# A change to a kernel

A Trainium2 kernel in raw Bass. Each change is traced through the code before it is run; then its result is given, and at the end why.

## The inputs

From the reference program:

~~~python
D_MODEL = 1024
BATCH = 1
SEQ = 256
DEPTH = 2
HEAD_DIM = 64
ATT_HEADS = D_MODEL // HEAD_DIM
ATT_WIDTH = ATT_HEADS * HEAD_DIM
ROT_DIM = HEAD_DIM // 4
ROPE_THETA = 500000.0
DILATED_PATTERNS = ((128, 1), (512, 4), (2048, 16))
MAX_REACH = 2048
Q_BLOCK = 128
SSM_WIDTH = D_MODEL // 2
SSM_GROUP = 16
SSM_GROUPS = SSM_WIDTH // SSM_GROUP
SSM_STATE = 64
POOL_WIDTH = 2 * D_MODEL
POOL_WINDOWS = (2, 4, 8, 16)
POOL_GROUP = POOL_WIDTH // len(POOL_WINDOWS)
EVEN_IN = 4 * ATT_WIDTH + 2 * SSM_WIDTH
EVEN_OUT = ATT_WIDTH + SSM_WIDTH
ODD_IN = 2 * POOL_WIDTH
N_EVEN = (DEPTH + 1) // 2
N_ODD = DEPTH // 2
RMS_EPS = 1e-6
RET_HEAD_DIM = 128
RET_WIDTH = D_MODEL // 2
RET_HEADS = RET_WIDTH // RET_HEAD_DIM
HGRN_HEAD_DIM = 128
HGRN_WIDTH = D_MODEL - RET_WIDTH
HGRN_HEADS = HGRN_WIDTH // HGRN_HEAD_DIM
MIX_WIDTH = RET_WIDTH + HGRN_WIDTH
IN_WIDTHS = [RET_WIDTH] * 4 + [HGRN_WIDTH] * 5
IN_COLS = sum(IN_WIDTHS)
RET_CHUNK = 128
HGRN_CHUNK = 64
ROPE_BASE = 10000.0
def setup_inputs(seed=0):
    out = dict(first_inputs(seed))
    for name, value in second_inputs(seed + 1).items():
        if name != "x":
            out[name + "_2"] = value
    return out
def setup_inputs(seed=0):
    import zlib
    import numpy as np
    out = dict(_drawn_inputs(seed))
    spreads = {}
    factors = {'ssm_a_re': 8.0,
     'ssm_glu_b': 5.917,
     'norm1_g_2': 2.822,
     'ret_norm_g_2': 6.363,
     'hgrn_norm_g_2': 6.573,
     'lower_bounds_2': 8.0,
     'norm2_g_2': 4.292,
     'final_norm_g_2': 2.832}
    for name, (base, spread) in spreads.items():
        noise = np.random.default_rng([zlib.crc32(name.encode()), seed]).standard_normal(out[name].shape)
        drawn = base * np.exp(spread * noise) if base else spread * noise
        out[name] = __import__('jax').numpy.asarray(drawn.astype(out[name].dtype))
    for name, factor in factors.items():
        out[name] = (out[name] * factor).astype(out[name].dtype)
    return out
~~~

## The kernel

This version passes the check below. Parts that the changes do not touch are left out, as marked.

~~~python
from contextlib import ExitStack
import math
from itertools import product
import numpy as np
import concourse.bass as bass
from concourse import mybir
F32 = mybir.dt.float32
F32R = mybir.dt.float32r
U8 = mybir.dt.uint8
ALU = mybir.AluOpType
ACT = mybir.ActivationFunctionType
X = mybir.AxisListType.X
P = 128
S = 256
D = 1024
NT = S // P
DC = D // P
# ... lines 18 to 21 left out
SL = 4
SB = S // SL
WINDOWS = (2, 4, 8, 16)
POOL_W = 2048
RH, RD = 4, 128
LEVELS = 8
NE, CAP, FF = 16, 32, 1024
EPS = 1e-6
RING = 6
EXTRA, EXTRA_AT = 4, 3584
# ... lines 32 to 59 left out
NCON = _at
def constants():
    con = np.zeros((P, NCON), np.float32)
    put = lambda name, a: con.__setitem__((slice(None), slice(*CON[name])), np.asarray(a, np.float32).reshape(P, -1))
    put("ident", np.eye(P))
    i, j = np.arange(S)[:, None], np.arange(S)[None, :]
    d = i - j
    mult = (d <= 128).astype(float) + ((d % 4 == 0) & (d <= 512)) + ((d % 16 == 0) & (d <= 2048))
    logm = np.where((d >= 0) & (mult > 0), np.log(np.maximum(mult, 1)), MASKED)
    put("attmask", np.concatenate([logm[:P, :P], logm[P:, :]], 1))
    pos = np.arange(S, dtype=np.float32)
    inv = (np.float32(500000.0) ** (-np.arange(0, ROT, 2, dtype=np.float32) / ROT)).astype(np.float32)
    ang = pos[:, None] * inv[None, :]
    tok = lambda a: a.reshape(NT, P, -1).transpose(1, 0, 2)
    put("rope_c", tok(np.cos(ang)))
    put("rope_s", tok(np.sin(ang)))
    put("block_start", np.broadcast_to(SL * np.arange(SB), (P, SB)))
    put("not_first", np.broadcast_to(np.arange(SB) > 0, (P, SB)))
    inv = (np.float32(10000.0) ** (-np.arange(64, dtype=np.float32) / 64)).astype(np.float32)
    ang = pos[:, None] * inv[None, :]
    put("rot_c", tok(np.cos(ang)))
    put("rot_s", tok(np.sin(ang)))
    put("quarter", np.full((P, 1), 0.25))
    put("round", np.full((P, 1), ROUND))
    put("unround", np.full((P, 1), -ROUND))
    put("pool_fix", np.broadcast_to(np.concatenate([w / np.minimum(np.arange(8) + 1.0, w) for w in WINDOWS[:3]]), (P, 24)))
    put("slots", np.broadcast_to(np.arange(1, CAP + 1), (P, CAP)))
    pool = np.zeros((P, 3 * P), np.float32)
    win = WINDOWS[3]
    mt = (((d >= 0) & (d < win)) / np.minimum(i + 1.0, win) - (d == 0)).T
    pool[:, :S] = mt[:P]
    pool[:, S:] = mt[P:, P:]
    lg = np.log1p(-(2.0 ** (-5.0 - np.arange(RH))))
# ... lines 93 to 99 stand in the diff
        masks[:, l] = (a // (2 * h) == b // (2 * h)) & (a // h != b // h)
    return con, pool.reshape(P, -1), decay.reshape(P, -1), masks.reshape(P, -1)
SSM_STEPS = {1: "U", 5: "G0 G1 G2 G3", 6: "G4 G5 G6 G7", 7: "V0 V1", 10: "T0 T1", 11: "T2 T3", 13: "V2", 15: "V3", 17: "Y0",
# ... lines 103 to 107 left out
        self.eng, self.sem, self.n = eng, sem, 0
# ... lines 109 to 116 left out
def build(nc, a, out):
    with ExitStack() as ctx:
        def sb(name, shape, dt=F32):
            return ctx.enter_context(nc.sbuf_tensor(name, shape, dt))
        def sem(name):
            return ctx.enter_context(nc.semaphore(name))
        WORK = 17920
        BOARD = WORK + DC * S
        shared = [("ring", [P, RING, SLOT]), ("xs", [P, NT, D]), ("board", [P, BOARD])]
        with ExitStack() as names:
            ring, xs, board = [names.enter_context(nc.sbuf_tensor(n, shape, F32)) for n, shape in shared]
        ring_r, xs_r, board_r = [sb(n + "_parts", shape, F32R) for n, shape in shared]
        work, work_r = board[:, 0:WORK], board_r[:, 0:WORK]
        xT, xT_r = [b[:, WORK:BOARD].rearrange("p (c s) -> p c s", c=DC) for b in (board, board_r)]
# ... lines 131 to 135 left out
        con = sb("con", [P, NCON])
# ... lines 137 to 139 left out
        DP = [ctx.enter_context(nc.psum_tensor(f"dense{i}", [P, 2, 512], F32)) for i in range(2)]
        WB = [ctx.enter_context(nc.psum_tensor(f"bank{i}", [P, 512], F32)) for i in range(4)]
# ... lines 142 to 147 left out
        ident = cn("ident")
# ... lines 149 to 154 left out
        q_tok = area(0, "p (i n) -> p i n", i=NT, n=D)
# ... lines 156 to 165 left out
        cs = area(6144, "p (f n) -> p f n", f=2, n=SSM_TILES * SB)
        u_steps = area(8192, "p (c i b) -> p c i b", c=4, i=SL, b=SB)
        u_blocks = area(9216, "p (t b) -> p t b", t=SSM_TILES, b=SB)
        y_blocks = u_blocks
        state = [area(14336 + 512 * k, "p (f n) -> p f n", f=2, n=4 * SB) for k in range(2)]
        by_sin = area(15360, "p (f n) -> p f n", f=2, n=4 * SB)
        by_cos = area(15872, "p (f n) -> p f n", f=2, n=4 * SB)
        b_rows = area(9216, "p (c f n) -> p c f n", c=4, f=2, n=P)
        skip = sb("skip", [P, SSM_TILES])
# ... lines 175 to 178 left out
        rtmp = sb("rtmp", [P, 512])
        whole = rtmp[:].rearrange("p (f n) -> p f n", f=2)
        by_re = area(16896, "p (f t m) -> p f t m", f=2, t=SSM_TILES, m=32)
        by_im = row[:].rearrange("p (f t m) -> p f t m", f=2, t=SSM_TILES)
        steps = row[:].rearrange("p (t b) -> p t b", t=SSM_TILES)
        eps = sb("eps", [P, 1])
        warm = sb("warm", [P, 1])
        yg = uT
        sg = area(16896, "p (c s) -> p c s", c=4, s=S)
        esc = [area(at, "p (h k n) -> p h k n", h=2, k=3, n=P) for at in (14336, 15872)]
        escT = area(15104, "p (h k n) -> p h k n", h=2, k=3, n=P)
        nmax = area(16640, "p (h i) -> p h i", h=HEADS, i=NT)
# ... lines 191 to 193 left out
        x0_hi = ring_r[:, RING - 1, 0:2048].rearrange("p (c s) -> p c s", c=DC)
        x0_lo = ring_r[:, RING - 1, 2048:4096].rearrange("p (c i s) -> p c i s", c=DC, i=NT)
        yg_hi = work_r[:, 0:1024].rearrange("p (c s) -> p c s", c=4)
        yg_lo = work_r[:, 16896:17920].rearrange("p (c i s) -> p c i s", c=4, i=NT)
        m0_hi = work_r[:, 0:2048].rearrange("p (c s) -> p c s", c=DC)
        m0_lo = work_r[:, 6144:8192].rearrange("p (c s) -> p c s", c=DC)
# ... lines 200 to 210 left out
        x_lo = xs_r[:].rearrange("p i (c s) -> p c i s", c=DC)
# ... lines 212 to 245 left out
        xeT = next_area("p (k c) -> p k c", k=DC, c=CAP)
# ... lines 247 to 262 left out
        zeros = work_r[:, 3072:3584]
        stat = sb("stat", [P, 8, 8])
        ones = sb("ones", [P, 1])
# ... lines 266 to 272 stand in the diff
        def by_rows(w, k0, nk):
            return w[k0 * P:(k0 + nk) * P, :].rearrange("(k p) n -> p k n", p=P), nk, w.shape[1]
        wi = a["even_w_in"][0]
        for lo in (4096, 0, 512, 1024, 1536, 2048, 2560, 4608, None, 3072, 3584):
            units.append(by_columns(a["ssm_glu_w"][0], SSM_W, 0, 512) if lo is None else by_columns(wi, D, lo, 512))
        for k0 in (8, 0, 4):
            units.append(by_rows(a["even_w_out"][0], k0, 4))
        for n in (3, 0, 1, 2, 4, 5, 6, 7):
            units.append(by_columns(a["odd_w_in"][0], D, 512 * n, 512))
        for g in range(4):
            units.append(by_columns(a["pool_w"][0][g], 512, 0, 512))
        for k in range(4):
            units.append(by_rows(a["odd_w_out"][0], 4 * k, 4))
        FIRST2, OUT2, MOE = [], [], []
        for l in range(2):
            FIRST2.append(len(units))
            for lo in (0, 2048, 2560, 3072, 3584, 512, 1024, 4096, 1536):
                units.append(by_columns(a["w_in_2"][l], D, lo, 512))
            OUT2.append(len(units))
            for k in (1, 0):
                units.append(by_rows(a["w_out_2"][l], 4 * k, 4))
            MOE.append(len(units))
            units += [None] * (6 * NE)
        TURNS = (NE - HEAD_E) // TURN_E
        landed = [sem(f"landed{i}") for i in range(RING + EXTRA)]
        unit_done = sem("unit_done")
        WHOLE = (FIRST2[1],)
        SPLIT = [u for u in range(1, len(units)) if units[u] and u not in WHOLE]
        LAST_X = 10
        user, place, high_place, slot_no, count_in, loads = [], [], [], [], [], [0] * (RING + EXTRA + 1)
# ... lines 303 to 314 left out
        for u in range(len(units)):
            slot_no.append(RING + extras[u][0] if extras[u] else ring_slot(place[u]))
            loads[slot_no[u]] += 1
            count_in.append(loads[slot_no[u]])
        SECOND = [15, FIRST2[0], FIRST2[0] + 1]
        QUARTERED = SECOND + [FIRST2[l] + n for l in range(2) for n in (6, 7)]
# ... lines 321 to 326 left out
        def slot_of(u, parts=None):
            _, k, n = units[u]
            of = lambda mem, t, at=0: mem[:, ring_slot(t), at:at + k * n].rearrange("p (k n) -> p k n", k=k)
            if not parts:
                return of(ring, place[u])
            return of(ring_r, high_place[u], SLOT // 2 if high_place[u] == place[u] else 0), of(ring_r, place[u])
# ... lines 333 to 340 left out
        x_lo_done = sem("x_lo_done")
        gs_lo_done = sem("gs_lo_done")
# ... lines 343 to 349 stand in the diff
        cmat_in = sem("cmat_in")
        pool_in = sem("pool_in")
# ... lines 352 to 403 left out
        summed = sem("summed")
        weighed = sem("weighed")
# ... lines 406 to 412 stand in the diff
        lb_diff = sem("lb_diff")
        lb_sig = sem("lb_sig")
# ... lines 415 to 460 left out
        LV = 3 + 2 * (LEVELS - 1)
        PICKED = range(1, LEVELS - 2)
        PLAIN = [0, LEVELS - 2, LEVELS - 1, LEVELS]
        LP = 2 * len(PLAIN)
        block = ctx.enter_context(nc.Block())
        @block.sync
        def _(sp):
# ... lines 468 to 480 stand in the diff
                    load(u)
                halves = [a[n][l].rearrange("e (p k) n -> e p k n", k=DC) for n in ("w_gate_2", "w_up_2")]
                down = a["w_down_2"][l].rearrange("e (z p r) n -> e p z r n", z=2, r=4)
                def load_moe(e, j, turn=None):
                    u = MOE[l] + j
                    s = slot_no[u]
                    if turn is not None:
                        sp.wait_ge(unit_done, turn * (6 * TURN_E) + (u - WHEEL + 1))
                    elif j > HALVED:
                        sp.wait_ge(unit_done, u - (WHEEL if j - HALVED > WHEEL else WHEEL + 2) + 1)
                    elif s >= RING:
                        if s == RING:
                            sp.wait_ge(gm_sb, 4 * (l + 1))
                        sp.wait_ge(*((unit_done, OUT2[l] + 1), (rp_ps, RH * (l + 1)), (ho_ps, l + 1), (lg_ps, l + 1))[s - RING])
                    else:
                        sp.wait_ge(unit_done, free_at(place[u]))
                    j = j % 6
                    if j < 4:
                        src = halves[j % 2][bass.ds(e, 1), :, 4 * (j // 2):4 * (j // 2) + 4, :]
                        src, dst = src.rearrange("o p k n -> (o p) k n"), slot_mem(s).rearrange("p (k n) -> p k n", k=4)
                    elif turn is None and e == NE - 1 and j == 5:
                        for n in range(4):
                            src = down[e, :, 1, n, :]
                            dst = slot_mem(s)[:, n * FF:(n + 1) * FF]
                            sp.dma_start(dst, src).then_inc(tail_in[n - 1] if n else landed[s], 16)
                        return
                    else:
                        src = down[bass.ds(e, 1), :, j - 4, :, :].rearrange("o p r n -> (o p) r n")
                        dst = slot_mem(s).rearrange("p (r n) -> p r n", r=4)
                    sp.dma_start(dst, src).then_inc(landed[s], 16)
                load_moe(0, 2)
                for u in range(OUT2[l], MOE[l]):
                    load(u)
                load_moe(0, 3)
                for j in range(6 * (HEAD_E + TURN_E)):
                    if j not in (2, 3, HALVED):
                        load_moe(j // 6, j)
                    if j in (1, ONCE):
                        sp.wait_ge(*((rot_done, 8 * (l + 1)) if j == 1 else (lg_exp, 2 * (l + 1))))
                        n = int(j == ONCE)
                        sp.dma_start(half_mem[n], down[HALVED // 6, :, 0, 2 * n:2 * n + 2, :].rearrange("p b n -> p (b n)")).then_inc(half_in[n], 16)
                with sp.Fori(1, TURNS) as turn:
# ... lines 523 to 526 left out
            for i in range(NT):
                for b in range(2):
                    half = slice(512 * b, 512 * b + 512)
                    sp.wait_ge(final_done, 2 * i + b + 1)
                    sp.dma_start(out[i * P:(i + 1) * P, half], xs[:, i, half]).then_inc(out_sent, 16)
            sp.wait_ge(out_sent, 16 * 2 * NT)
        @block.gpsimd
# ... lines 534 to 539 stand in the diff
            for i in range(SL):
# ... lines 541 to 547 stand in the diff
                for i in range(NT):
                    x1, x2 = hv[:, i, :, 0:8], hv[:, i, :, 8:16]
                    cc = cn("rope_c").rearrange("p (i c) -> p i c", i=NT)[:, i:i + 1, :].to_broadcast([P, HEADS, 8])
                    ss = cn("rope_s").rearrange("p (i c) -> p i c", i=NT)[:, i:i + 1, :].to_broadcast([P, HEADS, 8])
                    t4 = [rtmp[:, n * P:(n + 1) * P].rearrange("p (h c) -> p h c", c=8) for n in range(4)]
# ... lines 553 to 558 left out
                    gp.wait_ge(rope_done, 4 * w + 2 * i + 2)
            for n in range(HEADS // 2):
                gp.wait_ge(summed, n + 1)
# ... lines 562 to 565 left out
                if n == 3:
                    gp.wait_ge(ssm_done, 1)
                    gp.dma_start(row[:], a["post_norm"][0:1, :].partition_broadcast(P)).then_inc(row_in, 16)
                    own.link(g.tensor_copy(gs_hi, gsT))
                    g.tensor_tensor(gs_lo, gsT, gs_hi.bitcast(F32), ALU.subtract).then_inc(gs_lo_done, 1)
            gp.wait_ge(pv_done, HEADS // 2)
            gp.dma_start(poolm, a["pool_mat"]).then_inc(pool_in, 16)
            gp.wait_ge(x_ready, 2)
            gp.dma_start(row[:], a["post_norm"][1:2, :].partition_broadcast(P)).then_inc(row_in, 16)
            gp.wait_ge(x_ready, 4)
            n_rot = 0
            for l in range(2):
                for w, t in enumerate((rq_tok, rk_tok)):
                    gp.wait_ge(dense_out, 26 + 11 * l + (1, 8)[w])
                    hv = t.rearrange("p i (h c) -> p i h c", c=RD)
                    for i in range(NT):
# ... lines 582 to 592 left out
                        gp.wait_ge(rot_done, n_rot)
                gp.wait_ge(sel_ready, l + 1)
                with gp.Fori(0, NE) as e:
                    gp.wait_ge(csel_sb, e + (NE * l + 1))
                    gp.wait_ge(gt_ps, e + ((NE + 1) * l + 1))
# ... lines 598 to 601 left out
            gp.wait_ge(rot_done, n_rot)
            gp.wait_ge(unit_done, MOE[1] + HALVED + 1)
            gp.dma_start(row[:], a["final_norm_g_2"].rearrange("(o n) -> o n", o=1).partition_broadcast(P)).then_inc(row_in, 16)
        @block.scalar
        def _(act):
# ... lines 607 to 634 left out
            def gain_high(i, at):
                for half in range(2):
                    c = slice(4 * half, 4 * half + 4)
                    act.wait_ge(gained, 2 * (at + i) + half + 1)
                    s.activation(xT_r[:, c, i * P:(i + 1) * P], xs[:].rearrange("p i (c s) -> p c i s", c=DC)[:, c, i, :],
                                 ACT.Copy).then_inc(gain_hi, 1)
            def tok_out(u, dst, lo, scale=1.0, d=None):
                act.wait_ge(unit_done, u + 1)
                s.activation(dst[:, :, lo:lo + 512], DP[u % 2 if d is None else d][:], ACT.Copy, scale=scale).then_inc(dense_out, 1)
            def t_out(u, dst, c0, func=ACT.Copy, d=None):
                act.wait_ge(unit_done, u + 1)
                s.activation(dst[:, c0:c0 + 4, :], DP[u % 2 if d is None else d][:].rearrange("p b (c s) -> p (b c) s", c=2),
# ... lines 647 to 657 left out
            s.activation(small[:, 5, :], small[:, 4, :], ACT.Exp).then_inc(tiny, 1)
            act.wait_ge(tiny, 3)
# ... lines 660 to 668 stand in the diff
                act.wait_ge(bmat_ps, 1)
                s.activation(bmat[:, 8 * k:8 * k + 8].rearrange("p t f m -> p (t f m)"), WB[k][:], ACT.Copy).then_inc(bmat_sb, 1)
            def sincos(c):
                act.wait_ge(frac_ready, 2)
                angle = cs[:, :, 4 * SB * c:4 * SB * (c + 1)]
# ... lines 674 to 682 left out
            def gelu(c):
                act.wait_ge(y_ps, c + 1)
                s.activation(y_blocks[:, 4 * c:4 * c + 4, :], WB[2 + c % 2][:, 0:S].rearrange("p (t b) -> p t b", t=4),
                             ACT.Gelu_apprx_tanh).then_inc(yb_sb, 1)
            def tokens_out(i):
                act.wait_ge(yt_ps, 1)
                s.activation(yg.rearrange("p c (b i) -> p i c b", i=SL)[:, i],
# ... lines 690 to 698 left out
            def high_part(u):
                act.wait_ge(landed[slot_no[u]], 16 * count_in[u])
                if high_place[u] > place[u] and free_at(high_place[u]):
                    act.wait_ge(unit_done, free_at(high_place[u]))
                s.activation(slot_of(u, True)[0], slot_of(u), ACT.Copy).then_inc(hi_done, 1)
            def high_half(u, half):
                if half == 0:
                    act.wait_ge(landed[slot_no[u]], 16 * count_in[u])
                    act.wait_ge(unit_done, free_at(high_place[u]))
                k = slice(4 * half, 4 * half + 4)
# ... lines 709 to 714 stand in the diff
                blocks_in(j)
# ... lines 716 to 722 stand in the diff
            for c in range(4):
                sincos(c)
# ... lines 725 to 735 left out
            for i in range(SL):
# ... lines 737 to 751 left out
            act.wait_ge(unit_done, 9)
# ... lines 753 to 818 left out
            for l in range(2):
# ... lines 820 to 832 left out
                for d in range(2):
                    high_part(u + 4 + d)
                    act.wait_ge(unit_done, u + d + 3)
# ... lines 836 to 846 left out
                def plain(n):
# ... lines 848 to 850 left out
                    for tl in range(NT):
                        src = WB[2 * (n % 2) + tl][:].rearrange("p (h t) -> p h t", h=RH)
                        if n in (0, LEVELS):
                            s.activation((cross if n else pairs)[:, tl], src, ACT.Copy).then_inc(lv_plain, 1)
# ... lines 855 to 907 left out
                with act.Fori(0, NE) as e:
                    act.wait_ge(unit_done, e * 6 + (MOE[l] + 4))
# ... lines 910 to 919 left out
        def _(dve):
# ... lines 921 to 1040 left out
            def low_part(u, quarter=None):
                if u in SECOND and quarter < 2:
                    dve.wait_ge(hi_half, SECOND.index(u) + 1)
                else:
                    dve.wait_ge(hi_done, SPLIT.index(u) + 1)
                hi, lo = slot_of(u, True)
                if quarter is None:
                    tt(lo, slot_of(u), hi.bitcast(F32), ALU.subtract).then_inc(lo_done, 1)
                    return
                k = slice(units[u][1] * quarter // 4, units[u][1] * (quarter + 1) // 4)
                tt(lo[:, k], slot_of(u)[:, k], hi[:, k].bitcast(F32), ALU.subtract).then_inc(lo_done, 1)
            dve.wait_ge(x_hi_done, 1)
            tt(x0_lo, xT[:].rearrange("p c (i s) -> p c i s", i=NT),
               x0_hi.bitcast(F32).rearrange("p c (i s) -> p c i s", i=NT), ALU.subtract).then_inc(x_lo_done, 1)
            dve.wait_ge(bmat_sb, 2)
            z = bmat.rearrange("p t f m -> p f t m")
            for i in reversed(range(SL)):
                times(z, sm(3), sm(4))
# ... lines 1059 to 1069 stand in the diff
            own.link(tt(sm(10), sm(10), sm(11), ALU.add))
            own.link(v.reciprocal(sm(10), sm(10)))
            own.go(tt(sm(11), sm(1), vc("a_re"), ALU.mult))
# ... lines 1073 to 1085 left out
            for d in range(1, SL):
# ... lines 1087 to 1091 left out
            def whole_block(t):
                if t == 0:
                    dve.wait_ge(skip_in, 16 * SL)
# ... lines 1095 to 1100 stand in the diff
                        sm(0).unsqueeze(2).to_broadcast([P, SSM_TILES, SB]), ALU.mult))
            own.go(ts(cs[:, 0, :], cs[:, 1, :], 0.25, None, ALU.add))
            own.link(ts(nearest[1], cs[:, 1, :], ROUND, None, ALU.add))
# ... lines 1104 to 1110 left out
            tt(steps, sm(2).unsqueeze(2).to_broadcast([P, SSM_TILES, SB]),
               cn("not_first").unsqueeze(1).to_broadcast([P, SSM_TILES, SB]), ALU.mult).then_inc(dve_own, 1)
# ... lines 1113 to 1187 left out
            def pool(g):
# ... lines 1189 to 1191 left out
                src = u_g
                for k in range(g + 1):
                    dst = sums[k % 2]
                    own.link(tt(dst[:, :, here], src[:, :, here], src[:, :, PAD - (1 << k):PAD + S - (1 << k)], ALU.add))
                    src = dst
                first = src[:, :, PAD:PAD + 8]
                own.link(tt(first, first, cn("pool_fix")[:, 8 * g:8 * g + 8].unsqueeze(1).to_broadcast([P, 4, 8]), ALU.mult))
                stt(u_g[:, :, here], src[:, :, here], 1.0 / w, u_g[:, :, here], ALU.mult, ALU.subtract).then_inc(mixed, 1)
# ... lines 1200 to 1228 left out
            for g, more in enumerate(((24, 25), (), (26,), ())):
                for u in more:
                    low_part(u)
                dve.wait_ge(unit_done, 23 + g)
                d = DP[g % 2]
# ... lines 1234 to 1237 left out
                c = slice(4 * g, 4 * g + 4)
# ... lines 1239 to 1242 left out
            for i in range(NT):
                add_rows(i, 2)
                for n in range(2):
                    low_part(FIRST2[0] + i, n)
# ... lines 1247 to 1249 left out
                if i == 0:
                    for n in range(2, 4):
                        low_part(FIRST2[0], n)
                gain_out(i, "n1_0", x_lo2)
            for n in range(2, 4):
# ... lines 1255 to 1260 stand in the diff
                    low_part(u + n)
                flat = lambda t: t.rearrange("p h s -> p (h s)")
# ... lines 1263 to 1276 left out
                def pick(n):
                    dve.wait_ge(lv_ps, 9 * l + n + 1)
                    for tl in range(NT):
                        src = WB[2 * (n % 2) + tl][:].rearrange("p (h t) -> p h t", h=RH)
                        m = masks[:, n:n + 1, :].to_broadcast([P, RH, P])
                        v.copy_predicated(pairs[:, tl], m, src).then_inc(lv_sb, 1)
# ... lines 1283 to 1290 left out
                def lengthen_keys(n):
                    if n <= LEVELS:
                        _, _, kv, by = operands(n)
                        dve.wait_ge(km_ready, (LEVELS - 1) * l + n - 1)
# ... lines 1295 to 1299 left out
                for n in range(2, LEVELS + 1):
                    dve.wait_ge(lv_ps, 9 * l + n)
                    dve.wait_ge(lv_ready, LV * l + 2 * n)
                    qv, by, _, _ = operands(n)
# ... lines 1304 to 1350 left out
                def add_half(i, b):
                    half = slice(512 * b, 512 * b + 512)
                    tt(x[:, i, half], x[:, i, half], DP[i][:, b, :], ALU.add).then_inc((x_half, x_ready)[b], 1)
# ... lines 1354 to 1359 left out
                tt(zeros, con[:, 0:512], con[:, 0:512], ALU.subtract).then_inc(zero_set, 1)
                inverse(0)
                dve.wait_ge(unit_done, MOE[l])
# ... lines 1363 to 1397 left out
                def expert_out(e):
                    dve.wait_ge(unit_done, e * 6 + (MOE[l] + 6))
# ... lines 1400 to 1423 left out
                for i in range(NT):
                    for b in range(2):
                        dve.wait_ge(*((sc_y, NE * (l + 1)) if i + b else (sc_first, l + 1)))
                        tt(x[:, i, 512 * b:512 * b + 512].rearrange("p (r n) -> p r n", r=2),
                           x[:, i, 512 * b:512 * b + 512].rearrange("p (r n) -> p r n", r=2),
                           DP[b][:, :, 256 * i:256 * i + 256], ALU.add).then_inc(x_ready, 1)
                if l == 0:
# ... lines 1431 to 1442 left out
                    for i in range(NT):
                        for half in range(2):
                            c = slice(4 * half, 4 * half + 4)
# ... lines 1446 to 1451 left out
            for i in range(NT):
                inverse(i)
                for b in range(2):
                    half = slice(512 * b, 512 * b + 512)
# ... lines 1456 to 1458 left out
        def _(pe):
            mm, tr = nc.tensor.matmul, nc.tensor.transpose
            def arrived(u):
                if u in SPLIT:
                    pe.wait_ge(lo_done, vector_lows(u))
                else:
                    pe.wait_ge(landed[slot_no[u]], 16 * count_in[u])
# ... lines 1466 to 1468 left out
                        step()
            def products(o, x_parts, y_parts, start, stop):
# ... lines 1471 to 1476 stand in the diff
                arrived(u)
                for i in range(NT):
                    for k in range(nk):
# ... lines 1480 to 1484 left out
                        else:
                            last = mm(d[:, i, :], act_T[:, k, i, :], w[:, k, :], start=k == 0, stop=k == nk - 1)
                last.then_inc(unit_done, 1)
            def opening_unit(u, low, d, hi_at):
# ... lines 1489 to 1494 stand in the diff
                        for k in range(4 * half, 4 * half + 4):
                            mm(d[:, i, :], xT_r[:, k, rows], w[0][:, k, :], start=k == 0, stop=False)
                            mm(d[:, i, :], xT_r[:, k, rows], w[1][:, k, :], start=False, stop=False)
                    tile_in_xT()
# ... lines 1499 to 1504 stand in the diff
                w = slot_of(u, u in SPLIT)
                nk = units[u][1]
                arrived(u)
                for c in range(4):
                    ahead(slots, c)
                    for k in range(nk):
                        if u in SPLIT:
                            last = products(d[:, c // 2, (c % 2) * S:(c % 2 + 1) * S].rearrange("p (i s) -> p i s", i=NT),
                                            [t[:, k, c * P:(c + 1) * P] for t in w],
                                            [act_T[0][:, k, :].rearrange("p (i s) -> p i s", i=NT), act_T[1][:, k]],
                                            k == 0, k == nk - 1)
                            continue
                        last = mm(d[:, c // 2, (c % 2) * S:(c % 2 + 1) * S], w[:, k, c * P:(c + 1) * P],
                                  act_T[:, k, :], start=k == 0, stop=k == nk - 1)
                last.then_inc(unit_done, 1)
            def rows_unit(u, act_T, first, last_unit, slots=(), late=(), tiles=(0, 1), halfway=None, done=True):
                w = slot_of(u, u in SPLIT)
                arrived(u)
                for at, i in enumerate(tiles):
                    for n in range(2):
                        ahead(slots, 2 * at + n)
                        for k in range(4):
# ... lines 1527 to 1530 left out
                            if u in SPLIT:
                                last = products(DP[i][:, n, :], [t[k][:, i * P:(i + 1) * P] for t in act_T],
# ... lines 1533 to 1535 left out
                            last = mm(DP[i][:, n, :], act_T[k][:, i * P:(i + 1) * P], w[:, k, 512 * n:512 * n + 512],
# ... lines 1537 to 1541 left out
                if done:
                    last.then_inc(unit_done, 1)
            count = {"xs": 0, "xT": 0, "full": 0}
            def transpose_x(i):
                transpose_rows(xs, i)
            def transpose_rows(rows, i):
                for half in range(2):
# ... lines 1549 to 1551 left out
                    for c in range(4):
                        last = tr(WB[2 * i + half][:, c * P:(c + 1) * P],
                                  rows[:, i, (4 * half + c) * P:(4 * half + c + 1) * P], ident)
                    last.then_inc(xt_ps, 1)
# ... lines 1556 to 1561 stand in the diff
            tile_in_xT()
            tile_in_xT()
            tiles_of = lambda c: range(4 * c, 4 * c + 4)
            def b_transposes(_):
                pe.wait_ge(bmat_in, 16)
                for c in range(4):
                    for f in range(2):
                        last = tr(WB[c // 2][:].rearrange("p (c j f m) -> p c f j m", c=2, j=4, f=2)[:, c % 2, f], b_rows[:, c, f, :],
                                  ident)
                last.then_inc(bmat_ps, 1)
# ... lines 1572 to 1583 stand in the diff
                    pe.wait_ge(bpow_ready, 1)
                    pe.wait_ge(u_sb, 4)
                if k >= 2:
                    pe.wait_ge(bt_sb, k - 1)
                for f in range(2):
                    for t in range(2):
                        last = tr(WB[2 + k % 2][:, (2 * f + t) * P:(2 * f + t + 1) * P], bpow[f][:, 2 * k + t, :], ident)
                last.then_inc(bt_ps, 1)
# ... lines 1592 to 1597 stand in the diff
                    pe.wait_ge(bt_sb, SSM_TILES // 2 - 1 + c)
                for t in tiles_of(c):
                    o = WB[2 + c % 2][:, P * (t % 4):P * (t % 4) + P]
                    for i in range(1, SL):
                        mm(o[32 * i:32 * i + 32, 0:32 * i], bmat[:, t, 0, :], cn("none")[:, 0:32 * i], start=True, stop=True)
                    for f in range(2):
                        for i in range(SL):
                            last = mm(o[32 * i:32 * i + 32, 32 * i:P], bmat[:, t, f, :], cpow[f][:, t, 0:P - 32 * i],
                                      start=f == 0, stop=f == 1, skip_group_check=True)
                last.then_inc(within_ps, 1)
            def drives(c):
# ... lines 1609 to 1612 left out
                for f in range(2):
                    for t in tiles_of(c):
                        last = mm(WB[c % 2][:, (4 * f + t % 4) * SB:(4 * f + t % 4 + 1) * SB], bpow[f][:, t, :],
                                  u_blocks[:, t, :], start=True, stop=True)
                last.then_inc(drive_ps, 1)
            def outputs(c):
# ... lines 1619 to 1624 left out
                for t in tiles_of(c):
                    o, at = WB[2 + c % 2][:, SB * (t % 4):SB * (t % 4) + SB], SB * (t % 4)
                    mm(o, within[t], u_blocks[:, t, :], start=True, stop=False, skip_group_check=True)
                    for f in range(2):
                        last = mm(o[:, 1:SB], cpow[f][:, t, :], state[c % 2][:, f, at:at + SB - 1], start=False, stop=f == 1,
                                  skip_group_check=True)
                last.then_inc(y_ps, 1)
# ... lines 1632 to 1643 stand in the diff
                src = q_tok if b < 4 else k_tok
                if b == 0:
                    pe.wait_ge(rope_done, 8)
# ... lines 1647 to 1649 left out
                for c in range(2):
                    for i in range(NT):
                        ch = 2 * (b % 4) + c
                        last = tr(WB[b % 4][:, (2 * c + i) * P:(2 * c + i + 1) * P], src[:, i, ch * P:(ch + 1) * P], ident)
                last.then_inc(qk_ps, 1)
            def scores(n):
# ... lines 1656 to 1659 left out
                for q, cols, keys in ((slice(0, P), slice(0, P), slice(0, P)), (slice(P, S), slice(P, 3 * P), slice(0, S))):
                    for h in range(2):
                        r = slice(64 * h, 64 * h + 64)
                        last = mm(WB[h][:, cols], qT[r, n, q], kT[r, n, keys], start=True, stop=True)
                last.then_inc(sc_ps, 1)
            def turned(n):
# ... lines 1666 to 1668 left out
                for h in range(2):
                    for k in range(3):
                        last = tr(WB[2 + h][:, k * P:(k + 1) * P], esc[n % 2][:, h, k, :], ident)
                last.then_inc(et_ps, 1)
            def values(n):
                pe.wait_ge(et_sb, 2 * n + 2)
                for i, j, k, start, stop in ((0, 0, 0, True, True), (1, 0, 1, True, False), (1, 1, 2, False, True)):
                    for h in range(2):
                        r, at = slice(64 * h, 64 * h + 64), (2 * n + h) * HD
                        last = mm(WB[2 + i][r, 3 * P:4 * P], v_tok[:, j, at:at + HD], escT[:, h, k, :], start=start, stop=stop,
                                  skip_group_check=True)
                last.then_inc(pv_done, 1)
            PAIR_STEP = {"S": scores, "T": turned, "O": values}
            def pair_slots(m):
                return [[at(PAIR_STEP[w[0]], int(w[1:])) for w in PAIR_STEPS.get(4 * (m - 8) + c, "").split()] for c in range(4)]
# ... lines 1684 to 1691 stand in the diff
                if m < 7:
                    slots = [[at(SSM_STEP[w[0]], int(w[1:] or 0)) for w in SSM_STEPS.get(4 * (m - 1) + c, "").split()]
# ... lines 1694 to 1696 left out
                    token_unit(m, (x0_hi, x0_lo), DP[m % 2], slots)
                elif m == 7:
                    t_unit(m, (x0_hi, x0_lo), DP[m % 2], [[at(qk_transposes, 2 * c), at(qk_transposes, 2 * c + 1)] for c in range(4)])
                else:
                    if m == 8:
                        pe.wait_ge(yg_lo_done, 1)
                    t_unit(m, (yg_hi, yg_lo) if m == 8 else (x0_hi, x0_lo), DP[m % 2], pair_slots(m))
# ... lines 1704 to 1706 left out
                      pair_slots(11))
            for n in range(2):
# ... lines 1709 to 1714 stand in the diff
                pe.wait_ge(dense_out, 16 + 1)
                for b in range(2):
                    for c in range(2):
                        ch = slice((2 * b + c) * P, (2 * b + c + 1) * P)
                        o = WB[b][:, c * S:(c + 1) * S]
                        mm(o, u_tok[:, 0, ch], poolm[:, 0:S], start=True, stop=False)
                        last = mm(o[:, P:S], u_tok[:, 1, ch], poolm[:, S:3 * P], start=False, stop=True)
                    last.then_inc(mix_ps, 1)
            for g in range(4):
# ... lines 1724 to 1727 left out
                if g == 0:
                    opening_unit(14, x_lo, DP[0], 0)
                else:
                    t_unit(14 + g, (xT_r, x_lo), DP[g % 2], [[], [at(pooled, 3)], [], []] if g == 1 else ())
            for g in range(4):
                pe.wait_ge(dense_out, 16 + 4 + g - 1)
                t_unit(18 + g, (xT_r, x_lo), DP[g % 2])
            for g in range(4):
# ... lines 1736 to 1740 left out
                c = slice(4 * g, 4 * g + 4)
                t_unit(22 + g, (mix_hi[:, c, :], mix_lo[:, c, :].rearrange("p c (i s) -> p c i s", i=NT)), DP[g % 2])
# ... lines 1743 to 1752 left out
            for l in range(2):
                u, DO = FIRST2[l], 26 + 11 * l
                def full_rows():
                    count["full"] += 2
                    pe.wait_ge(full_ready, count["full"])
                def full_half():
# ... lines 1759 to 1764 stand in the diff
                    if 1 <= n < LEVELS:
                        pe.wait_ge(km_ready, (LEVELS - 1) * l + n)
# ... lines 1767 to 1770 left out
                    for tl in range(NT):
                        for h in range(RH):
# ... lines 1773 to 1776 left out
                            elif n == LEVELS:
# ... lines 1778 to 1785 left out
                            last = mm(o, x_, y_, start=True, stop=True)
                    last.then_inc(lv_ps, 1)
                def hgrn_out():
                    pe.wait_ge(lv_plain, LP * (l + 1))
                    for j in range(NT):
                        for h in range(RH):
                            o, c = WB[2 + j][:, h * P:(h + 1) * P], slice(h * P, (h + 1) * P)
                            mm(o, pairs[:, j, h, :], v2_tok[:, j, c], start=True, stop=False)
# ... lines 1794 to 1841 left out
                def logits(i, half):
                    count["xT"] += 1
                    pe.wait_ge(xT_ready, count["xT"])
# ... lines 1845 to 1878 left out
                pe.wait_ge(router_in, 32)
# ... lines 1880 to 1919 left out
                def expert(e, j0, turn=None, more=True):
                    one = e + (NE * l + 1)
                    def in_place(j):
                        s = slot_no[MOE[l] + j0 + j]
                        had = 16 * count_in[MOE[l] + j0 + j]
                        pe.wait_ge(landed[s], had if turn is None else turn * (16 * (6 * TURN_E // WHEEL)) + had)
                        return slot_mem(s)
                    pe.wait_ge(xe_sb, one)
                    for j in range(4):
# ... lines 1929 to 1936 left out
                        last.then_inc(unit_done, 1)
# ... lines 1938 to 1950 left out
                    for j in range(2):
                        halves = turn is None and j0 + 4 + j == HALVED
                        w = None if halves else in_place(4 + j)
                        for qq in range(2):
                            for b in range(2):
# ... lines 1956 to 1960 left out
                                for r in range(4):
                                    at = (0 if halves else qq * 2 * FF) + b * FF + 256 * r
                                    last = mm(WB[3][32 * r:32 * r + 32, 0:256], hidT[:, b, 32 * q:32 * q + 32],
                                              (half_mem[qq] if halves else w)[:, at:at + 256], start=q == 0 and b == 0, stop=q == 3 and b == 1,
                                              skip_group_check=True)
                        last.then_inc(unit_done, 1)
# ... lines 1967 to 2030 left out
~~~

## The check

Each version is built for the chip and then run in the instruction-level simulator with its race detector on. The run must end, and the outputs must be finite and agree with the reference within bounds. A version can fail by a data race, a semaphore race, a deadlock, NaN or inf, wrong values, a read of memory that it has not written, or a refusal by the build. The simulator fills memory that was never written with NaN and refuses most reads of bytes that still belong to an earlier tile.

## Change 1, to the kernel above

~~~diff
--- before.py
+++ after.py
@@ -93,7 +93,7 @@
     dec = np.exp(lg[:, None, None] * np.abs(d)[None]) * RD ** -0.5
     decay = dec.reshape(RH, NT, P, S).transpose(2, 0, 1, 3).astype(np.float32)
     a, b = np.arange(P)[:, None], np.arange(P)[None, :]
-    masks = np.zeros((P, LEVELS, P), np.float32)
+    masks = np.zeros((P, LEVELS, P), np.uint8)
     masks[:, 0] = a == b
     for l in range(1, LEVELS):
         h = 1 << (l - 1)
@@ -266,7 +266,6 @@
         lbt = sb("lbt", [P, 3, RH])
         wr = sb("wr", [P, 2, DC, NE])
         masks = sb("masks", [P, LEVELS, P], U8)
-        raw_masks = q_tok[:, 0, :]
         units = []
         def by_columns(w, rows, lo, n):
             return w[0:rows, lo:lo + n].rearrange("(k p) n -> p k n", p=P), rows // P, n
@@ -343,7 +342,10 @@
         yg_hi_done = sem("yg_hi_done")
         yg_lo_done = sem("yg_lo_done")
         g_lo_done = sem("g_lo_done")
+        still_set = sem("still_set")
         small_in = sem("small_in")
+        rest_in = sem("rest_in")
+        first_half = sem("first_half")
         x_in = [sem(f"x_in{i}") for i in range(NT)]
         vec_in = sem("vec_in")
         bmat_in = sem("bmat_in")
@@ -406,7 +408,6 @@
         at_sb = sem("at_sb")
         out_sent = sem("out_sent")
         masks_in = sem("masks_in")
-        masks_set = sem("masks_set")
         router_in = sem("router_in")
         decay_in = sem("decay_in")
         rot_done = sem("rot_done")
@@ -468,13 +469,18 @@
             sp.dma_start(vec[:], a["vectors"]).then_inc(vec_in, 16)
             for i in range(NT):
                 sp.dma_start(x[:, i, :], a["x"][0][i * P:(i + 1) * P, :]).then_inc(x_in[i], 16)
-            sp.dma_start(con[:], a["constants"]).then_inc(small_in, 16)
+            sp.dma_start(con[:, 0:P], a["constants"][:, 0:P]).then_inc(small_in, 16)
+            src, _, _ = units[0]
+            for k, landed_half in ((0, first_half), (4, landed[slot_no[0]])):
+                sp.dma_start(slot_of(0)[:, k:k + 4], src[:, k:k + 4]).then_inc(landed_half, 16)
             def load(u):
                 src, k, n = units[u]
                 if free_at(place[u]):
                     sp.wait_ge(unit_done, free_at(place[u]))
                 sp.dma_start(slot_of(u), src).then_inc(landed[slot_no[u]], 16)
-            for u in range(FIRST2[0]):
+            load(1)
+            sp.dma_start(con[:, P:NCON], a["constants"][:, P:NCON]).then_inc(rest_in, 16)
+            for u in range(2, FIRST2[0]):
                 load(u)
             for l in range(2):
                 for u in range(FIRST2[l], OUT2[l]):
@@ -534,6 +540,7 @@
         def _(gp):
             own = Chain(gp, pool_own)
             g = nc.gpsimd
+            g.memset(rtmp[:, 0:P], 0.0).then_inc(still_set, 1)
             gp.wait_ge(x_in[0], 16)
             gp.dma_start(b_rows, a["ssm_b"].rearrange("p (c f n) -> p c f n", c=4, f=2)).then_inc(bmat_in, 16)
             lo, hi = VEC["ssm_d"]
@@ -541,7 +548,9 @@
                 gp.dma_start(skip[32 * i:32 * i + 32, :].rearrange("p (j c) -> p j c", j=4),
                              a["vectors"][:, lo:hi].rearrange("(j m) c -> m j c", j=4)).then_inc(skip_in, 16)
             gp.wait_ge(xt_ps, 4)
+            gp.wait_ge(landed[slot_no[1]], 16)
             gp.dma_start(cmat, a["ssm_c"].rearrange("p (f t m) -> p f t m", f=2, t=SSM_TILES)).then_inc(cmat_in, 16)
+            gp.wait_ge(rest_in, 16)
             for w, t in enumerate((q_tok, k_tok)):
                 gp.wait_ge(dense_out, 3 + 2 * w)
                 hv = t.rearrange("p i (h c) -> p i h c", c=HD)
@@ -660,9 +669,6 @@
             s.activation(small[:, 6, :], small[:, 5, :], ACT.Ln).then_inc(tiny, 1)
             act.wait_ge(tiny_v, 2)
             s.activation(small[:, 8:10, :], small[:, 8:10, :], ACT.Sin, scale=TURN).then_inc(tiny, 1)
-            act.dma_start(raw_masks, a["pair_masks"]).then_inc(masks_in, 16)
-            for l in range(2):
-                act.dma_start(wr[:, l], a["w_router_2"][l].rearrange("(k p) e -> p k e", p=P)).then_inc(router_in, 16)
             act.wait_ge(xT_ready, 4)
             s.activation(x0_hi, xT[:], ACT.Copy).then_inc(x_hi_done, 1)
             for k in range(2):
@@ -709,6 +715,9 @@
                 s.activation(slot_of(u, True)[0][:, k], slot_of(u)[:, k], ACT.Copy).then_inc((hi_half, hi_done)[half], 1)
             high_part(1)
             high_part(2)
+            act.dma_start(masks[:].rearrange("p l n -> p (l n)"), a["pair_masks"]).then_inc(masks_in, 16)
+            for l in range(2):
+                act.dma_start(wr[:, l], a["w_router_2"][l].rearrange("(k p) e -> p k e", p=P)).then_inc(router_in, 16)
             act.wait_ge(unit_done, 1)
             s.activation(u_steps, DP[0][:].rearrange("p z (c b i) -> p (z c) i b", c=2, i=SL), ACT.Copy).then_inc(dense_out, 1)
             for j in range(4):
@@ -716,7 +725,6 @@
             high_part(3)
             for k in range(SSM_TILES // 2):
                 bpow_transposed(k)
-            act.wait_ge(masks_set, 1)
             tok_out(1, q_tok, 0, HD ** -0.5)
             high_part(4)
             tok_out(2, q_tok, 512, HD ** -0.5)
@@ -1059,11 +1067,9 @@
                 z = pair(B_AT + 32 * i)
                 own.go(tt(z[:, 0], by_re[:, 0], by_im[:, 1], ALU.subtract))
                 own.link(tt(z[:, 1], by_re[:, 1], by_im[:, 0], ALU.add))
-                if i in (1, 2):
-                    low_part(3 - i)
+                if i >= 2:
+                    low_part(4 - i)
             v.memset(stat[:, 7, 0:1], 0.0).then_inc(bpow_ready, 1)
-            dve.wait_ge(masks_in, 16)
-            v.tensor_copy(masks[:].rearrange("p l n -> p (l n)"), raw_masks).then_inc(masks_set, 1)
             own.go(ts(sm(1), sm(3), -1.0, None, ALU.add))
             own.go(tt(sm(10), vc("a_re"), vc("a_re"), ALU.mult))
             own.link(tt(sm(11), vc("a_im"), vc("a_im"), ALU.mult))
@@ -1095,6 +1101,7 @@
                 dve.wait_ge(within_ps, t // 4 + 1)
                 stt(within[t], ident, skip[:, 4 * (t % 4) + t // 4:4 * (t % 4) + t // 4 + 1], WB[2 + t // 4 % 2][:, P * (t % 4):P * (t % 4) + P], ALU.mult,
                     ALU.add).then_inc(within_sb, 1)
+            dve.wait_ge(rest_in, 16)
             turns = lambda f: cs[:, f, :].rearrange("p (t b) -> p t b", t=SSM_TILES)
             nearest = [by_re.rearrange("p f t m -> p (f t m)"), by_im.rearrange("p f t m -> p (f t m)")]
             own.link(tt(turns(1), cn("block_start").unsqueeze(1).to_broadcast([P, SSM_TILES, SB]),
@@ -1255,6 +1262,7 @@
                 low_part(FIRST2[0] + 1, n)
             tt(lbt[:, 0, :], vc("lb1"), vc("lb0"), ALU.subtract).then_inc(lb_diff, 1)
             v.memset(ones[:], 1.0).then_inc(zero_set, 1)
+            dve.wait_ge(masks_in, 16)
             for l in range(2):
                 u, DO = FIRST2[l], 26 + 11 * l
                 for n in (2, 3):
@@ -1471,6 +1479,9 @@
                 mm(o, x_parts[0], y_parts[0], start=start, stop=False)
                 mm(o, x_parts[0], y_parts[1], start=False, stop=False)
                 return mm(o, x_parts[1], y_parts[0], start=False, stop=stop)
+            def busy(o, rounds, w=ident):
+                for _ in range(rounds):
+                    mm(o[:, 0:P], w, w, start=True, stop=True)
             def token_unit(u, act_T, d, slots=()):
                 w = slot_of(u, u in SPLIT)
                 nk = units[u][1]
@@ -1489,6 +1500,7 @@
                 w = slot_of(u, True)
                 arrived(u)
                 for i in range(NT):
+                    busy(d[:, i, :], ((5, 7), (0, 4))[hi_at // 4][i])
                     rows = slice(i * P, (i + 1) * P)
                     for half in range(2):
                         pe.wait_ge(gain_hi, hi_at + 2 * i + half + 1)
@@ -1499,6 +1511,7 @@
                     for k in range(DC):
                         last = mm(d[:, i, :], low[:, k, i, :], w[0][:, k, :], start=False, stop=k == DC - 1)
                     if i == 0:
+                        busy(WB[2][:], (2, 9)[hi_at // 4])
                         transpose_x(1)
                 last.then_inc(unit_done, 1)
             def t_unit(u, act_T, d, slots=()):
@@ -1556,6 +1569,8 @@
             def tile_in_xT():
                 count["xT"] += 2
                 pe.wait_ge(xT_ready, count["xT"])
+            pe.wait_ge(still_set, 1)
+            busy(WB[0][:], 16, rtmp[:, 0:P])
             pe.wait_ge(small_in, 16)
             for i in range(NT):
                 transpose_x(i)
@@ -1572,12 +1587,11 @@
             def blocks(_):
                 pe.wait_ge(dense_out, 1)
                 pe.wait_ge(bmat_sb, 2)
-                for c in range(4):
-                    for i in range(SL):
-                        for j in range(4):
-                            r = slice(32 * j, 32 * j + 32)
-                            last = mm(WB[j][32 * i:32 * i + 32, SB * c:SB * c + SB], ident[r, r],
-                                      u_steps[r, c, i, :], start=True, stop=True)
+                for i in range(SL):
+                    for j in range(4):
+                        r = slice(32 * j, 32 * j + 32)
+                        last = mm(WB[j][32 * i:32 * i + 32, 0:S].rearrange("p (c b) -> p c b", c=4), ident[r, r],
+                                  u_steps[r, :, i, :], start=True, stop=True)
                 last.then_inc(u_ps, 1)
             def bpow_transposes(k):
                 if k == 0:
@@ -1592,6 +1606,7 @@
             def within_blocks(c):
                 if c == 0:
                     pe.wait_ge(cpow_ready, 1)
+                    pe.wait_ge(rest_in, 16)
                 if c >= 2:
                     pe.wait_ge(within_sb, 4 * (c - 1))
                 else:
@@ -1632,12 +1647,11 @@
             def by_token(_):
                 pe.wait_ge(yb_sb, 4)
                 pe.wait_ge(drive_used, 4)
-                for c in range(4):
-                    for j in range(4):
-                        for i in range(SL):
-                            t, r = 4 * c + j, slice(32 * i, 32 * i + 32)
-                            last = mm(WB[i][32 * j:32 * j + 32, SB * c:SB * c + SB], ident[r, r], y_blocks[r, t, :],
-                                      start=True, stop=True)
+                for j in range(4):
+                    for i in range(SL):
+                        r = slice(32 * i, 32 * i + 32)
+                        last = mm(WB[i][32 * j:32 * j + 32, 0:S].rearrange("p (c b) -> p c b", c=4), ident[r, r],
+                                  y_blocks.rearrange("p (c j) b -> p j c b", j=4)[r, j], start=True, stop=True)
                 last.then_inc(yt_ps, 1)
             SSM_STEP = {"U": blocks, "G": bpow_transposes, "T": within_blocks, "V": drives, "Y": outputs, "R": by_token}
             def qk_transposes(b):
@@ -1684,8 +1698,16 @@
             def at(step, n):
                 return lambda: step(n)
             read_out = (1, 2, 3, 4, 5, 6, 7, 8, 12, 13, 14)
-            b_transposes(0)
-            t_unit(0, xT, DP[0])
+            w = slot_of(0)
+            for half in range(2):
+                pe.wait_ge(*((landed[slot_no[0]], 16) if half else (first_half, 16)))
+                for c in range(4):
+                    if half == 0 and c == 1:
+                        b_transposes(0)
+                    for k in range(4 * half, 4 * half + 4):
+                        last = mm(DP[0][:, c // 2, (c % 2) * S:(c % 2 + 1) * S], w[:, k, c * P:(c + 1) * P], xT[:, k, :],
+                                  start=k == 0 and c % 2 == 0, stop=k == DC - 1, skip_group_check=True)
+            last.then_inc(unit_done, 1)
             for m in range(1, 11):
                 if m > 1:
                     pe.wait_ge(dense_out, read_out[m - 2])
@@ -1709,6 +1731,7 @@
                 pe.wait_ge(at_sb, 2 * n + 2)
                 rows_unit(12 + n, [[t[:, 4 * n + c, :] for c in range(4)] for t in (m0_hi, m0_lo)], False, n == 1,
                           () if n else pair_slots(12))
+            busy(WB[0][:], 3)
             transpose_x(0)
             pe.wait_ge(pool_in, 16)
             def pooled(_):
@@ -1759,6 +1782,7 @@
                     count["full"] += 1
                     pe.wait_ge(full_ready, count["full"])
                 if l:
+                    busy(WB[0][:], 12)
                     transpose_x(0)
                 def level(n):
                     pe.wait_ge(lv_ready, LV * l + (2 * n + 1 if n >= 2 else 3))
~~~

### Trace

1. The hunks in order.
- `masks` on the host becomes uint8. `raw_masks` (F32 in `q_tok`) is gone.
- Semaphores: `still_set`, `rest_in`, `first_half` in; `masks_set` out.
- Sync: `con[:, 0:P]` on `small_in`; unit 0 in halves on `first_half` and `landed[slot_no[0]]`; unit 1; `con[:, P:NCON]` on `rest_in`; units 2 on.
- GpSimd: memset of `rtmp[:, 0:P]`; waits on `landed[slot_no[1]]` and `rest_in`.
- ScalarE: mask and router DMAs move after `high_part(2)`, masks straight into `masks`; the `masks_set` wait goes.
- VectorE: `low_part(1)`, `low_part(2)` at i=3, 2; mask copy removed; waits on `rest_in` and, before the layer loop, `masks_in`.
- TensorE: `busy` dummy products into `WB[0]`, `WB[2]`, `d[:, i]`; `blocks` and `by_token` with 256-column products; a `rest_in` wait in `within_blocks`; unit 0 unrolled in two halves.

2. Masks. Who writes them before the first read? `act.dma_start(masks[:]...).then_inc(masks_in, 16)` moves P by 8·128 uint8 values into a U8 tile of the same shape, with no cast, as an HWDGE queue needs. The printed reader is `copy_predicated` in `pick`, on VectorE, after `dve.wait_ge(masks_in, 16)`. Sixteen is the full count of that one DMA. The DRAM declaration of `pair_masks` is not printed; the array handed over is uint8. The removed wait on ScalarE protected `q_tok` from being overwritten before the mask copy; no copy remains, so it goes with its reason. `router_in` still totals 32, which PE awaits.

3. Constants split. `ident` is P by 128; that it occupies the first P columns depends on a table left out, though it is put first. PE's transposes wait `small_in` and read only `ident`. Readers of the rest, among others: GpSimd rope tables come after `gp.wait_ge(rest_in, 16)`; VectorE's `block_start` and `not_first` come after its new wait; PE's `cn("none")` comes after the wait at c==0, and c=1..3 follow on the same queue. VectorE's `ident` in `whole_block` stands behind `within_ps`, which comes from PE, which has passed `small_in`. ScalarE's `sincos` waits `frac_ready`, whose producing lines are left out; the printed `cs` work it feeds on stands after VectorE's wait. ScalarE's and VectorE's early lines are partly left out, so an early use of `quarter` or `round` cannot be seen.

4. Can `rest_in` stall? Its DMA stands behind `load(1)`, which waits only if `free_at(place[1])` is nonzero; the placement lines are left out, but unit 1 is the second load in an empty six-slot ring. The first PE wait on `rest_in` is T0, step 10, inside unit m=3. Nothing that load 1 could need lies behind it.

5. Unit 0 halves. Slot 0 receives k 0..3 on `first_half`, k 4..7 on `landed[slot_no[0]]`; the latter gets 16 once, so `count_in` of later loads of that slot still agrees. PE waits each semaphore to its own 16.
Flags: half 0, c=0, k=0 has start and clears bank 0 of `DP[0]`; k=1..3 add. c=1, k=0 has start False on columns 256..511, whose bits are clear, so it overwrites. c=2 starts bank 1, c=3 behaves as c=1. Half 1 has no start at all, so all four column ranges accumulate, with stop at k=7. The Trainium skill's PSUM page describes this idiom: `first_mm` only on the first product in a bank, groups in disjoint columns. All outputs cover 128 partitions, so no quadrant is left uncleared. `skip_group_check=True` stands on every product.

6. `b_transposes` now falls between c=0 and c=1. It fills `WB[0]` and `WB[1]`, whose x transposes were evacuated before the two `tile_in_xT()` calls returned. It waits `bmat_in`, issued by GpSimd after `x_in[0]`; no cycle with unit 0.

7. `blocks`. Old: c, i, j with 64 columns each. New: for i=0, j=0 the output is `WB[0][0:32, 0:256]` seen as (4, 64), the input `u_steps[0:32, :, 0, :]`, shape [32, 4, 64]. Element (c, b) lands at 64c+b, as SB·c did. Middle trip i=2, j=1: quadrant 2 of bank `WB[1]`, row tile 1. Last: i=3, j=3. Each bank receives only row tile j, so different row tiles never share a bank. 256 columns fit a bank.

8. `by_token`. Old t = 4c+j; the new view `(c j)` with j inner, index j, yields c=0..3, so the same tiles. Row tile i goes only to `WB[i]`; output partitions 32j. The closing waits `yb_sb` 4 and `drive_used` 4 cover all sources and banks as before.

9. Moved `low_part`. Trips are i=3,2,1,0: `low_part(1)` at 3, `low_part(2)` at 2, order kept, so `lo_done` counts keep their meaning. Does VectorE waiting earlier on `hi_done` block ScalarE? ScalarE's executed path to `high_part(1)` needs `xT_ready` 4, `bmat_ps` and unit 1's arrival. `bmat_ps` comes from PE in unit 0. VectorE has already passed `bmat_sb` 2, so ScalarE is past `xT_ready` 4 and `bmat_ps`; unit 1's arrival needs only the second load in an empty ring (step 4). No cycle.

10. GpSimd's `gp.wait_ge(landed[slot_no[1]], 16)`. Could another increment meet it? The next load of that slot must wait for the earlier unit's release through `unit_done`, and unit 1's PE work follows ScalarE's own wait on that first landing. The value 16 is therefore made by the first DMA alone; later increments only exceed it.

11. `busy` operands. `rtmp[:, 0:P]` is zeroed by GpSimd and read by PE after `still_set`; GpSimd's own next printed writes to `rtmp` are the rope temporaries, behind `xt_ps` 4, which PE gives after these products. Any uses of `whole` are not printed. Later calls use `ident`, already landed. Each product has start and stop, 128 by 128 fp32, legal in PSUM.

12. Which unread PSUM could `busy` overwrite?
- `WB[0]`, first 16: nothing held yet; transposes follow in queue order.
- `WB[0]`, 3 rounds after unit 13: last used by `scores(7)`, consumed before `turned(7)` and `values(7)`, whose results unit 13 multiplies.
- Unit 14, `DP[0]` bank 0: held tile 0's projection, read by `add_rows(0, ...)`. `transpose_x(0)` earlier on PE reads the `xs` made from the x which that addition writes; its waits are among lines left out, but must cover that `xs`.
- `DP[0]` bank 1 in the second trip: same tensor, same cover.
- `WB[2]` before `transpose_x(1)`: last read for attention values, before `at_sb` 4 awaited by unit 13. On the second use, `tile_in_xT()` in unit 14's second trip shows those transposes evacuated.
- `WB[0]`, 12 rounds at l=1: expert lines using it are mostly left out; the down products on PE wait for hidden values made from the gate and up products.

The real products restart with `start=k == 0`, so dummy sums vanish.

13. Index check: `((5, 7), (0, 4))[hi_at // 4]` needs `hi_at` 0 or 4. Unit 14 passes 0; the other call is left out. FIRST2[1] is in `WHOLE`, so it has no split form for `opening_unit`, which leaves FIRST2[0] as the second caller; 4 fits the two tiles times two halves already counted.

14. Weighing. No printed line gives a fault. The riskiest new accesses are the dummy writes into `WB[2]` and `DP[0]` ahead of the ordinary waits; `tile_in_xT()`, the `at_sb` wait and tile 0's transposes close them. The remaining doubt is left-out readers of the constants and of `WB[0]` after the experts. The forecast is a pass.

Verdict before the run: it passes the check (chance of passing: 82 in 100).

### Result

The version passed the check. It also gave the right result on a Trainium2 chip.

## Why change 1 passed

A near version was refused by the build:

~~~text
AssertionError: ran out of SBUF while allocating tensor wr (dt.float32[128, 2, 8, 16]); need 1024B, have 432B (base=228912, top=229344)
  line 2053, in kernel: build(nc, args, out[0])
  line 268, in build: wr = sb("wr", [P, 2, DC, NE])
  line 120, in sb: return ctx.enter_context(nc.sbuf_tensor(name, shape, dt))
~~~

From that version to this one:

~~~diff
--- before.py
+++ after.py
@@ -184,5 +184,4 @@
         eps = sb("eps", [P, 1])
         warm = sb("warm", [P, 1])
-        still = sb("still", [P, 512], F32R)
         yg = uT
         sg = area(16896, "p (c s) -> p c s", c=4, s=S)
@@ -542,5 +541,5 @@
             own = Chain(gp, pool_own)
             g = nc.gpsimd
-            g.memset(still[:].bitcast(F32), 0.0).then_inc(still_set, 1)
+            g.memset(rtmp[:, 0:P], 0.0).then_inc(still_set, 1)
             gp.wait_ge(x_in[0], 16)
             gp.dma_start(b_rows, a["ssm_b"].rearrange("p (c f n) -> p c f n", c=4, f=2)).then_inc(bmat_in, 16)
@@ -1481,7 +1480,7 @@
                 mm(o, x_parts[0], y_parts[1], start=False, stop=False)
                 return mm(o, x_parts[1], y_parts[0], start=False, stop=stop)
-            def busy(o, rounds):
+            def busy(o, rounds, w=ident):
                 for _ in range(rounds):
-                    mm(o, still[:, 0:P], still[:], start=True, stop=True)
+                    mm(o[:, 0:P], w, w, start=True, stop=True)
             def token_unit(u, act_T, d, slots=()):
                 w = slot_of(u, u in SPLIT)
@@ -1572,5 +1571,5 @@
                 pe.wait_ge(xT_ready, count["xT"])
             pe.wait_ge(still_set, 1)
-            busy(WB[0][:], 16)
+            busy(WB[0][:], 16, rtmp[:, 0:P])
             pe.wait_ge(small_in, 16)
             for i in range(NT):
~~~

The change needs a zeroed operand for `busy(WB[0][:], 16, rtmp[:, 0:P])`, products issued before anything has arrived. It borrows `rtmp[:, 0:P]`, so no tensor is added and SBUF use is that of the passing kernel.

The near version instead allocated `still`, `[P, 512]` in F32R: 512 × 4 = 2048 bytes per partition. The message says `wr` needs 2 × 8 × 16 × 4 = 1024 bytes and 432 are left (229344 − 228912). Without `still`, 432 + 2048 = 2480 remain there; `wr` takes 1024 and `masks`, 8 × 128 bytes in U8, another 1024, leaving at most 432. The deciding rule, that no room remained, comes from the message.

Sharing `rtmp` needs an order. GpSimd's memset precedes PE's read by `still_set`. GpSimd's next printed use of `rtmp`, the rope temporaries, stands behind `gp.wait_ge(xt_ps, 4)`, which PE's transposes raise after the sixteen products; by the Trainium skill, matrix products complete in program order. Later `busy` calls default to `ident`, landed by then. The output is cut to `o[:, 0:P]` to match the 128-column operand.

The unrolled unit 0 holds because `start=k == 0 and c % 2 == 0` clears each bank of `DP[0]` once, before its disjoint column ranges are summed.

The trace in hindsight. The forecast was right. Step 11 decided the access that the near version bears on, and step 5 the riskiest arithmetic, the single start per bank. 

Steps 3, 4, 12 and 13 rested partly on left-out lines: the constant table, slot placement, the waits around `add_rows` and the expert banks, and the second caller of `opening_unit`. Step 11 left any uses of `whole` open. The simulator pass settles for this check that none of these races or reads unwritten bytes; the right result on the chip stands beside it. The trace formed no space sum; none was needed, since this version adds no SBUF tensor.

To carry over. When a change adds dummy work on scratch data in a kernel whose SBUF is nearly full, count whether the operand is a new tensor or a borrowed one; if borrowed, find the wait that holds its next writer until the dummy reads have completed.
